# A change to a kernel

A Trainium2 kernel in Tile. Each change is traced through the code before it is run; then its result is given, and at the end why.

## The inputs

From the reference program:

~~~python
D_MODEL = 1024
BATCH = 1
SEQ = 1024
DEPTH = 1
DEC_BATCH = 8
DEC_SEQ = 4
PAST_LEN = 256
PAGE_SIZE = 128
HG_HEADS = 4
HG_DK = 128
HG_DV = 128
HG_WIDTH = HG_HEADS * HG_DV
HG_CHUNK = 64
AT_HEADS = 4
AT_DH = 128
AT_WIDTH = AT_HEADS * AT_DH
IDX_HEADS = 8
IDX_DIM = 64
IDX_SCALE = (IDX_HEADS * IDX_DIM) ** -0.5
TOPK_MAX = 256
Q_BLOCK = 128
D_FF = 4 * D_MODEL
EPS = 1e-6
_WIDTHS = (HG_HEADS * HG_DK, HG_HEADS * HG_DK, HG_WIDTH, HG_WIDTH,
           AT_WIDTH, AT_WIDTH, AT_WIDTH,
           IDX_HEADS * IDX_DIM, IDX_DIM, IDX_HEADS,
           D_MODEL, D_MODEL)
D_IN = sum(_WIDTHS)
kernel_name = "hgrn2_dsa_gated_hybrid_step"
_drawn_inputs = setup_inputs
def setup_inputs(seed: int = 0) -> dict:
    key = jax.random.key(seed)
    ks = jax.random.split(key, 24)
    n_pages = PAST_LEN // PAGE_SIZE
    n_used = DEC_BATCH * n_pages
    n_phys = n_used + n_used // 4
    nrm = lambda k, shape, s: jax.random.normal(k, shape, jnp.float32) * s
    page_table = jax.random.permutation(ks[0], n_phys)[:n_used].reshape(DEC_BATCH, n_pages).astype(jnp.int32)
    return {
        "x_prompt": nrm(ks[1], (BATCH, SEQ, D_MODEL), 1.0),
        "x_sample": nrm(ks[2], (DEC_BATCH, DEC_SEQ, D_MODEL), 1.0),
        "cache_k": nrm(ks[3], (DEPTH, n_phys, PAGE_SIZE, AT_HEADS, AT_DH), 1.0),
        "cache_v": nrm(ks[4], (DEPTH, n_phys, PAGE_SIZE, AT_HEADS, AT_DH), 1.0),
        "cache_idx_k": nrm(ks[5], (DEPTH, n_phys, PAGE_SIZE, IDX_DIM), 1.0),
        "state_hgrn": nrm(ks[6], (DEPTH, DEC_BATCH, HG_HEADS, HG_DK, HG_DV), 0.3),
        "page_table": page_table,
        "lb_logits": nrm(ks[7], (DEPTH + 1, HG_HEADS * HG_DK), 0.5),
        "w_in": nrm(ks[8], (DEPTH, D_MODEL, D_IN), D_MODEL ** -0.5),
        "hg_norm": 1.0 + nrm(ks[9], (DEPTH, HG_DV), 0.01),
        "w_a": nrm(ks[10], (DEPTH, HG_WIDTH, D_MODEL), HG_WIDTH ** -0.5),
        "w_b": nrm(ks[11], (DEPTH, AT_WIDTH, D_MODEL), AT_WIDTH ** -0.5),
        "w_o": nrm(ks[12], (DEPTH, D_MODEL, D_MODEL), D_MODEL ** -0.5),
        "norm1": 1.0 + nrm(ks[13], (DEPTH, D_MODEL), 0.01),
        "norm2": 1.0 + nrm(ks[14], (DEPTH, D_MODEL), 0.01),
        "w_up": nrm(ks[15], (DEPTH, D_MODEL, D_FF), D_MODEL ** -0.5),
        "w_down": nrm(ks[16], (DEPTH, D_FF, D_MODEL), D_FF ** -0.5),
        "norm_f": 1.0 + nrm(ks[17], (D_MODEL,), 0.01),
    }
def setup_inputs(seed=0):
    import zlib
    import numpy as np
    out = dict(_drawn_inputs(seed))
    spreads = {}
    factors = {'hg_norm': 8.0, 'norm1': 4.258, 'norm2': 6.559, 'norm_f': 5.688}
    for name, (base, spread) in spreads.items():
        noise = np.random.default_rng([zlib.crc32(name.encode()), seed]).standard_normal(out[name].shape)
        drawn = base * np.exp(spread * noise) if base else spread * noise
        out[name] = __import__('jax').numpy.asarray(drawn.astype(out[name].dtype))
    for name, factor in factors.items():
        out[name] = (out[name] * factor).astype(out[name].dtype)
    return out
~~~

## The kernel

This version passes the check below. Parts that the changes do not touch are left out, as marked.

~~~python
import collections
import itertools
from contextlib import ExitStack
import concourse.bass as bass
import concourse.tile as tile
from concourse import mybir
from concourse.masks import make_identity
from concourse._compat import with_exitstack
F32 = mybir.dt.float32
F32R = mybir.dt.float32r
BF16 = mybir.dt.bfloat16
I32 = mybir.dt.int32
AF = mybir.ActivationFunctionType
ALU = mybir.AluOpType
AX = mybir.AxisListType
PSUM = bass.MemoryType.PSUM
D = 1024
NP = 1024
NS = 32
T = NP + NS
CH = 352
NCH = 3
NTB = 9
EPS = 1e-6
NEG = -1.0e30
LOW = -3.0e38
IDX_SCALE = 512 ** -0.5
AT_SCALE = 128 ** -0.5
TOPK = 256
TOPK_S = 65
TOPK_GROUPS = (((7, 2), True), ((6,), True), ((5, 4, 3), False))
LEVELS = (64, 32, 16, 8, 4, 2, 1)
N_UNITS = 26
DOTS_S, DOTS_L = "sstts", "sstsstss"
CUTS = (0, 352, 704, 1056)
GROUPS, FIRST_W = ((0,), (1,), (2,), (3, 4), (5, 6), (7, 8)), 2
TH, TC = 528, 264
ORDER = ("P1", "P2", "P6", "P5", "P7", "P4", "P3")
NU, NPAIR = 16, 14
CUT = ((0, 2, 6, 10, 14), (0, 3, 7, 11, 14), (0, 4, 8, 12, 14), (0, 4, 8, 12, 14))
JOBS = [("up", i, 0, 4) for i in range(NU)] + [("down", m, CUT[m][r], CUT[m][r + 1]) for r in range(4) for m in range(4)]
NJ = len(JOBS)
TAKE = {p: (NU - 1, NU - 1, NU, NU + 1)[p] if p < 4 else max(j for j in range(NU, NJ) if JOBS[j][2] <= p - 4 < JOBS[j][3])
        for p in range(NPAIR)}
SEVEN = [(0, "P1")] + [(j + (q == "P1"), q) for j in range(NJ) for q in ("P2", "P6", "P5", "P7", "P1", "P4", "P3")
                       if not (j == NJ - 1 and q == "P1")]
PT_ON_V = ((4, 4), (5, 4), (6, 4), (7, 4))
SEQ = "Q0 L G G Q1 G G G G G G Q2 G G P A1 A0 q3 S G1 k1 G1 A2 G1 G1 G1 G1 A3 E"
PUMP, PUMP_A, WAIT_S = 6, (1, 1, 2), 2
RING_O, RING_G = 2, 4
C_HQ, C_HF, C_HI, C_HOG, C_AQ, C_AK, C_AV, C_IQ, C_IK, C_GA, C_GB = (
    0, 512, 1024, 1536, 2048, 2560, 3072, 3584, 4096, 4168, 5192)
class Ring:
    def __init__(self, units, n):
        self.units = units
        self.ids = [units.free.popleft() for _ in range(n)]
        self.i = 0
    def get(self, shape, dtype, name):
        u = self.ids[self.i % len(self.ids)]
        self.i += 1
        return self.units.pool.tile(shape, dtype, name=name, tag=f"u{u}", bufs=1)
    def close(self):
        self.units.free.extend(self.ids)
class Units:
    def __init__(self, pool, n):
        self.pool = pool
        self.free = collections.deque(range(n))
        self.owner = {}
    def get(self, shape, dtype, name, late=False):
        u = self.free.pop() if late else self.free.popleft()
        t = self.pool.tile(shape, dtype, name=name, tag=f"u{u}", bufs=1)
        self.owner[id(t)] = (u, t)
        return t
    def put(self, *tiles):
        for t in tiles:
            self.free.append(self.owner.pop(id(t))[0])
@with_exitstack
def hybrid_step(ctx: ExitStack, tc, x_prompt, x_sample, cache_k, cache_v, cache_idx_k, state_hgrn,
                page_table, lb_logits, w_in, hg_norm, w_a, w_b, w_o, norm1, norm2, w_up, w_down,
                norm_f, y_prompt, y_sample, k_prompt, v_prompt, idxk_prompt, state_prompt,
                k_sample, v_sample, idxk_sample, state_sample, dbg=None):
    nc = tc.nc
    dbg = dbg or {}
    cst = ctx.enter_context(tc.tile_pool(name="cst", bufs=1))
    big = ctx.enter_context(tc.tile_pool(name="big", bufs=1))
    wp = ctx.enter_context(tc.tile_pool(name="wp", bufs=2))
    sm = ctx.enter_context(tc.tile_pool(name="sm", bufs=1))
    up = ctx.enter_context(tc.tile_pool(name="up", bufs=1))
    psum = ctx.enter_context(tc.tile_pool(name="psum", bufs=2, space=PSUM))
    U = Units(up, N_UNITS)
    def ps_g(name):
        return psum.tile([128, 512], F32, name=name, tag="g", bufs=2)
    def ps_t(name):
        return psum.tile([128, 512], F32, name=name, tag="t", bufs=2)
    def ps_s(name):
        return psum.tile([128, 2, 512], F32, name=name, tag="s", bufs=2)
    def col(ap2d, n):
        return ap2d.rearrange("o (k p) -> p (o k)", p=128)
    ident = cst.tile([128, 128], F32, name="ident")
    make_identity(nc, ident)
    ones = cst.tile([128, 128], F32, name="ones")
    nc.vector.memset(ones, 1.0)
    xT_d = tc.dram_tile([8, 128, T], F32, name="xT_d")
    sg_d = tc.dram_tile([2, 8, 128, T], F32, name="sg_d")
    q_d = tc.dram_tile([NS, 4, 128], F32, name="q_d")
    o_d = tc.dram_tile([4, 128, T], F32, name="o_d")
    hh = big.tile([128, 8, T], F32R, name="hh", tag="hh")
    hl = big.tile([128, 8, T], F32R, name="hl", tag="hl")
    def wload(rows, c0, nk, m, name):
        raw = wp.tile([128, nk, m], F32, name=name + "r", tag="wr", bufs=1)
        nc.sync.dma_start(raw, rows[:, c0:c0 + m].rearrange("(k p) m -> p k m", p=128))
        wh = wp.tile([128, nk, m], F32R, name=name + "h", tag="wh", bufs=2)
        wl = wp.tile([128, nk, m], F32R, name=name + "l", tag="wl", bufs=2)
        with tc.high_priority():
            nc.scalar.copy(wh, raw)
            nc.vector.tensor_tensor(wl, raw, wh.bitcast(F32), op=ALU.subtract)
        return wh, wl
    def gemm3(ps, ws, xs):
        n = len(ws)
        for k in range(n):
            (wh, wl), (xh, xl) = ws[k], xs[k]
            nc.tensor.matmul(ps, wh, xh, start=(k == 0), stop=False)
            nc.tensor.matmul(ps, wh, xl, start=False, stop=False)
            nc.tensor.matmul(ps, wl, xh, start=False, stop=(k == n - 1))
    def proj(c0, m, name, evac, after=None, w=None):
        wh, wl = w or wload(w_in[0], c0, 8, m, name)
        for c, (a, b) in enumerate(zip(CUTS, CUTS[1:])):
            sl = slice(a, b)
            ps = ps_g(name)[:m, :b - a]
            gemm3(ps, [(wh[:, k, :], wl[:, k, :]) for k in range(8)],
                  [(hh[:, k, sl], hl[:, k, sl]) for k in range(8)])
            with tc.high_priority():
                evac(ps, sl, c)
            if after:
                after()
    def proj_two(ms):
        for c, (a, b) in enumerate(zip(CUTS, CUTS[1:])):
            sl = slice(a, b)
            for name, evac, (wh, wl) in ms:
                ps = ps_g(name)[:, :b - a]
                gemm3(ps, [(wh[:, k, :], wl[:, k, :]) for k in range(8)],
                      [(hh[:, k, sl], hl[:, k, sl]) for k in range(8)])
                with tc.high_priority():
                    evac(ps, sl, c)
    def rstd_of(ss, n, scale, name):
        rt = sm.tile([128, 3, 9], F32, name=name, tag="rs", bufs=2)
        v, r, t = (rt[:ss.shape[0], a, :n] for a in range(3))
        nc.vector.tensor_scalar(v, ss, scale, EPS, op0=ALU.mult, op1=ALU.add)
        nc.scalar.activation(r, v, AF.Sqrt)
        nc.vector.reciprocal(r, r)
        nc.vector.scalar_tensor_tensor(t, r, -0.5, r, op0=ALU.mult, op1=ALU.mult)
        nc.vector.tensor_tensor(t, t, v, op=ALU.mult)
        nc.vector.scalar_tensor_tensor(r, t, 1.5, r, op0=ALU.add, op1=ALU.mult)
        return r
    def bcast_cols(ps, rcol, n, name):
        dg = sm.tile([128, 128], F32, name=name, tag="dg", bufs=2)
        nc.vector.tensor_scalar(dg[:n, :n], ident[:n, :n], rcol, None, op0=ALU.mult)
        nc.tensor.matmul(ps, ones[:n, :], dg[:n, :n], start=True, stop=True)
    g1 = U.get([128, 1024], F32, "g1")
    nc.gpsimd.dma_start(g1, bass.AP(tensor=norm1.tensor, offset=norm1.offset, ap=[[0, 128], [1, D]]))
    def tok(tb):
        n = 128 if tb < 8 else NS
        return n, slice(tb * 128, tb * 128 + n)
    zc = cst.tile([128, 1], F32, name="zc")
    nc.scalar.activation(zc, ones[:, 0:1], AF.Sqrt)
    hr = Ring(U, 6)
    xts = []
    first_w = None
    for grp in GROUPS:
        ss = sm.tile([128, 3], F32, name="ssx", tag="ssx", bufs=3)
        if 8 in grp:
            nc.vector.memset(ss, 1.0)
        hts = []
        for a, tb in enumerate(grp):
            n, cs = tok(tb)
            xt = U.get([128, 1024], F32, "xt")
            src = x_prompt[0, cs, :] if tb < 8 else x_sample.rearrange("s q d -> (s q) d")
            if tb < 2:
                for e, q_ in enumerate((nc.sync, nc.scalar)):
                    q_.dma_start(xt[:, e * 512:(e + 1) * 512], src[:, e * 512:(e + 1) * 512])
            else:
                nc.sync.dma_start(xt[:n], src)
            ht = hr.get([128, 1024], F32, "ht")
            nc.scalar.activation(ht[:n], xt[:n], AF.Square, accum_out=ss[:n, a:a + 1])
            xts.append(xt)
            hts.append(ht)
        if not first_w and grp[-1] >= FIRST_W:
            first_w = [wload(w_in[0], C_HI, 8, 128, "whi"), wload(w_in[0], C_HOG, 8, 128, "whog")]
        rs = rstd_of(ss[:, :len(grp)], len(grp), 1.0 / D, "rsx")
        for a, tb in enumerate(grp):
            n, cs = tok(tb)
            ht = hts[a]
            nc.vector.scalar_tensor_tensor(ht[:n], xts[tb][:n], rs[:n, a:a + 1], g1[:n], op0=ALU.mult, op1=ALU.mult)
            pst = ps_s("hTp")
            pv = pst.rearrange("p a (b c) -> p (a b) c", c=128)
            for k in range(8):
                nc.tensor.transpose(pv[:, k, :n], ht[:n, k * 128:(k + 1) * 128], ident[:n, :n])
            nc.scalar.copy(hh[:, :, cs], pv[:, :, :n])
            nc.vector.tensor_tensor(hl[:, :, cs], pv[:, :, :n], hh[:, :, cs].bitcast(F32), op=ALU.subtract)
    U.put(g1)
    hr.close()
    nc.vector.tensor_scalar(zc, rs[:, 0:1], 0.0, None, op0=ALU.mult)
    idr = cst.tile([128, 128], F32, name="idr")
    nc.vector.tensor_scalar(idr, ident, zc, None, op0=ALU.add)
    for tb in range(NTB):
        n, cs = tok(tb)
        xT = U.get([128, 8, 128], F32, "xT")
        for k0 in (0, 4):
            pst = ps_t("xTp")
            for k in range(4):
                nc.tensor.transpose(pst[:, k * 128:k * 128 + n], xts[tb][:n, (k0 + k) * 128:(k0 + k + 1) * 128],
                                    idr[:n, :n])
            nc.scalar.copy(xT[:, k0:k0 + 4, :n], pst.rearrange("p (k t) -> p k t", k=4)[:, :, :n])
        U.put(xts[tb])
        nc.gpsimd.dma_start(xT_d[:, :, cs].rearrange("k p t -> p k t"), xT[:, :, :n])
        U.put(xT)
    g2 = cst.tile([128, 8], F32, name="g2")
    nc.gpsimd.dma_start(g2, col(norm2, 8))
    gn = cst.tile([128, 1], F32, name="gn")
    nc.gpsimd.dma_start(gn, hg_norm.rearrange("o p -> p o"))
    lbl = cst.tile([128, 2, 4], F32, name="lbl")
    nc.sync.dma_start(lbl, lb_logits.rearrange("r (h p) -> p r h", p=128))
    lbt = cst.tile([128, 4, 4], F32, name="lbt")
    lb, oml, lm, ls = lbt[:, 0, :], lbt[:, 1, :], lbt[:, 2, :], lbt[:, 3, :]
    nc.vector.tensor_scalar(lbl, lbl, zc, None, op0=ALU.add)
    nc.vector.tensor_tensor(lm, lbl[:, 0, :], lbl[:, 1, :], op=ALU.max)
    nc.vector.tensor_tensor(lb, lbl[:, 0, :], lm, op=ALU.subtract)
    nc.vector.tensor_tensor(oml, lbl[:, 1, :], lm, op=ALU.subtract)
    nc.scalar.activation(lbt[:, 0:2, :], lbt[:, 0:2, :], AF.Exp)
    nc.vector.tensor_tensor(ls, lb, oml, op=ALU.add)
    nc.vector.reciprocal(ls, ls)
    nc.vector.tensor_tensor(lb, lb, ls, op=ALU.mult)
    nc.vector.tensor_scalar(lb, lb, 1.1e-19, None, op0=ALU.max)
    nc.vector.tensor_tensor(oml, oml, ls, op=ALU.mult)
    trip = cst.tile([128, 256], BF16, name="trip")
    nc.gpsimd.memset(trip, 0.0)
    nc.gpsimd.affine_select(trip[:, 128:], trip[:, 128:], pattern=[[-1, 128]], compare_op=ALU.is_ge,
                            fill=NEG, base=0, channel_multiplier=1)
    mk_u = U.get([128, T], I32, "mk_u")
    smask = mk_u[:, :T // 2].bitcast(BF16)
    lmask = mk_u[:, T // 2:T // 2 + 448].rearrange("p (l t) -> p l t", t=64)
    pm = U.get([128, T], F32, "pm")
    pen_s = pm[:, 0:288]
    vs_t = pm[:32, 288:800].rearrange("p (h d) -> p h d", h=4)
    p2_ = pm[:, 800:992].bitcast(BF16)
    nc.gpsimd.memset(smask, 1.0)
    nc.gpsimd.memset(smask[:, :NP].rearrange("p (c t) -> p c t", t=128)[:, :, 0:1], 0.0)
    nc.gpsimd.memset(smask[:, NP:].rearrange("p (c t) -> p c t", t=4)[:, :, 0:1], 0.0)
    pidx = cst.tile([128, 1], I32, name="pidx")
    nc.gpsimd.iota(pidx, pattern=[[0, 1]], base=0, channel_multiplier=1)
    scr = U.get([128, T], I32, "scr")
    tix = scr[:, 0:64]
    nc.gpsimd.iota(tix, pattern=[[1, 64]], base=0, channel_multiplier=0)
    for li, B in enumerate(LEVELS):
        lg = B.bit_length() - 1
        t1 = scr[:, 64 * (li + 1):64 * (li + 2)]
        pp = sm.tile([128, 2], I32, name="pp", tag="pp", bufs=2)
        nc.vector.tensor_scalar(pp[:, 0:1], pidx, lg + 1, None, op0=ALU.logical_shift_right)
        nc.vector.tensor_scalar(pp[:, 1:2], pidx, 2 * B - 1, None, op0=ALU.bitwise_and)
        nc.vector.tensor_scalar(pp[:, 1:2], pp[:, 1:2], float(B), 1000.0, op0=ALU.is_gt, op1=ALU.mult)
        nc.vector.tensor_tensor(pp[:, 0:1], pp[:, 0:1], pp[:, 1:2], op=ALU.add)
        nc.vector.tensor_scalar(t1, tix, lg, None, op0=ALU.logical_shift_right)
        nc.vector.tensor_tensor(lmask[:, li, :], t1, pp[:, 0:1].to_broadcast([128, 64]), op=ALU.is_equal)
    rep = cst.tile([32, 4, 32], F32, name="rep")
    nc.vector.tensor_copy(rep, ident[:32, :32][:, None, :].to_broadcast([32, 4, 32]))
    blk8 = cst.tile([32, 8], F32, name="blk8")
    sp4 = scr[:32, 512:576].rearrange("p (a b) -> p a b", a=2)
    pen_n = cst.tile([32, 32], F32, name="pen_n")
    nc.vector.tensor_scalar(sp4[:, 0, 0:1], pidx[:32], 2, None, op0=ALU.logical_shift_right)
    nc.vector.tensor_scalar(sp4[:, 1, :], tix[:32, :32], 2, None, op0=ALU.logical_shift_right)
    nc.vector.tensor_tensor(blk8, tix[:32, :8], sp4[:, 0, 0:1].to_broadcast([32, 8]), op=ALU.is_equal)
    nc.vector.tensor_tensor(pen_n, sp4[:, 1, :], sp4[:, 0, 0:1].to_broadcast([32, 32]), op=ALU.is_equal)
    nc.gpsimd.affine_select(pen_n, pen_n, pattern=[[-1, 32]], compare_op=ALU.is_ge, fill=0.0, base=0,
                            channel_multiplier=1)
    nc.vector.tensor_scalar(pen_n, pen_n, -1.0, -NEG, op0=ALU.add, op1=ALU.mult)
    U.put(scr)
    ptb = cst.tile([128, 16], I32, name="ptb")
    nc.gpsimd.dma_start(ptb, bass.AP(tensor=page_table.tensor, offset=page_table.offset,
                                     ap=[[0, 128], [1, 16]]))
    ids = cst.tile([128, 16], I32, name="ids")
    nc.vector.tensor_scalar(ids, ptb, 128.0, None, op0=ALU.mult)
    nc.vector.tensor_tensor(ids, ids, pidx.to_broadcast([128, 16]), op=ALU.add)
    ck_rows = cache_k.rearrange("a n p h d -> (a n p) (h d)")
    cv_rows = cache_v.rearrange("a n p h d -> (a n p) (h d)")
    ci_rows = cache_idx_k.rearrange("a n p d -> (a n p) d")
    def gather(dst, rows, j):
        nc.gpsimd.indirect_dma_start(out=dst, out_offset=None, in_=rows,
                                     in_offset=bass.IndirectOffsetOnAxis(ap=ids[:, j:j + 1], axis=0))
    ATs = [cst.tile([128, 32], F32, name=f"ATs{i}") for i in range(2)]
    AT = U.get([128, 8, 128], F32, "AT")
    nc.gpsimd.memset(AT, 0.0)
    for a in ATs:
        nc.gpsimd.memset(a, 0.0)
    er = Ring(U, 3)
    Qls = U.get([128, 2, T // 2], F32, "Qls")
    gates = [(w, j) for w in range(2) for j in range(8)]
    def gate_tile(after=None):
        w, j = gates.pop(0)
        def ev(ps, sl, c):
            gst = sm.tile([128, CH], F32, name="gst", tag="c352", bufs=2)
            nc.scalar.copy(gst, ps)
            nc.scalar.dma_start(sg_d[w, j][:, sl], gst)
        proj((C_GA, C_GB)[w] + j * 128, 128, "wgt", ev, after)
    def tail(h, pov, pos, sil):
        so = sm.tile([128, 9], F32, name="so", tag="so", bufs=2)
        nc.vector.memset(so, 1.0)
        sq = sm.tile([128, 128], F32, name="sq", tag="dg", bufs=2)
        for c in range(8):
            nc.scalar.activation(sq, pov[:, c, :], AF.Square, accum_out=so[:, c:c + 1])
        os_ = sm.tile([128, 2, NS], F32, name="os_", tag="os_", bufs=2)
        nc.scalar.copy(os_[:, 0, :], pos[:, :32])
        nc.vector.tensor_tensor(os_[:, 1, :], os_[:, 0, :], os_[:, 0, :], op=ALU.mult)
        psr = ps_t("oss")
        nc.tensor.matmul(psr[:NS, 0:1], os_[:, 1, :], ones[:, 0:1], start=True, stop=True)
        nc.vector.tensor_copy(so[:NS, 8:9], psr[:NS, 0:1])
        rs = rstd_of(so, 9, 1.0 / 128, "rso")
        on = U.get([128, 8, 128], F32, "on")
        nc.vector.tensor_tensor(on, pov, rs[:, :8][:, :, None].to_broadcast([128, 8, 128]), op=ALU.mult)
        psb = ps_s("oT")
        pbv = psb.rearrange("p a (b c) -> p (a b) c", c=128)
        for c in range(8):
            nc.tensor.transpose(pbv[:, c, :], on[:, c, :], ident)
        U.put(on)
        psb2 = ps_t("orbs")
        bcast_cols(psb2[:, :NS], rs[:NS, 8:9], NS, "dgo")
        o = U.get([128, T], F32, f"o{h}")
        nc.vector.scalar_tensor_tensor(o[:, :NP], psb.rearrange("p a b -> p (a b)"), gn, sil[:, :NP],
                                       op0=ALU.mult, op1=ALU.mult)
        nc.vector.scalar_tensor_tensor(o[:, NP:], os_[:, 0, :], gn, psb2[:, :NS], op0=ALU.mult, op1=ALU.mult)
        nc.vector.tensor_tensor(o[:, NP:], o[:, NP:], sil[:, NP:], op=ALU.mult)
        U.put(sil)
        nc.gpsimd.dma_start(o_d[h], o)
        U.put(o)
    tails = []
    for h in range(4):
        vT = U.get([128, T], F32, "vT")
        def ev_og(ps, sl, c):
            sg_ = sm.tile([128, CH], F32, name="sgo", tag="c352", bufs=2)
            sg_ = sg_[:, :sl.stop - sl.start]
            nc.scalar.activation(sg_, ps, AF.Sigmoid)
            nc.vector.tensor_tensor(sil[:, sl], ps, sg_, op=ALU.mult)
        def ev_i(ps, sl, c):
            nc.scalar.copy(vT[:, sl], ps)
        if h == 0:
            sil = U.get([128, T], F32, "sil")
            proj_two([("whi", ev_i, first_w[0]), ("whog", ev_og, first_w[1])])
        else:
            proj(C_HI + h * 128, 128, "whi", ev_i)
        vk = U.get([128, 8, 128], F32, "vk")
        vks = sm.tile([32, 128], F32, name="vks", tag="s128", bufs=2)
        def to_tok(srcT, dst, dst_s):
            pst = ps_s("tokp")
            pv = pst.rearrange("p a (b c) -> p (a b) c", c=128)
            for tb in range(8):
                nc.tensor.transpose(pv[:, tb, :], srcT[:, tb * 128:(tb + 1) * 128], ident)
            nc.scalar.copy(dst, pv)
            pq = ps_t("toks")
            nc.tensor.transpose(pq[:32, :128], srcT[:, NP:], ident)
            nc.vector.tensor_copy(dst_s, pq[:32, :128])
        to_tok(vT, vk, vks)
        U.put(vT)
        if tails:
            tail(*tails.pop())
        if h:
            sil = U.get([128, T], F32, "sil")
            proj(C_HOG + h * 128, 128, "whog", ev_og)
        q = U.get([128, T], F32, "q")
        proj(C_HQ + h * 128, 128, "whq", lambda ps, sl, c: nc.scalar.copy(q[:, sl], ps))
        b = U.get([128, T], F32, "b")
        kk = U.get([128, T], F32, "kk")
        def ev_f(ps, sl, c):
            nc.scalar.activation(b[:, sl], ps, AF.Sigmoid)
            nc.scalar.activation(kk[:, sl], ps, AF.Sigmoid, scale=-1.0)
        proj(C_HF + h * 128, 128, "whf", ev_f)
        nc.vector.tensor_scalar(b, b, oml[:, h:h + 1], lb[:, h:h + 1], op0=ALU.mult, op1=ALU.add)
        nc.vector.tensor_scalar(kk, kk, oml[:, h:h + 1], None, op0=ALU.mult)
        nc.scalar.activation(b, b, AF.Ln)
        nc.vector.tensor_tensor_scan(b, smask, b, 0.0, op0=ALU.mult, op1=ALU.add)
        kp = U.get([128, T], F32, "kp")
        bp = b[:, :NP].rearrange("p (c t) -> p c t", t=128)
        bs = b[:, NP:].rearrange("p (c t) -> p c t", t=4)
# ... lines 382 to 387 left out
        KT = U.get([128, 8, 128], F32, "KT")
        KTs = sm.tile([32, 128], F32, name="KTs", tag="s128", bufs=2)
# ... lines 390 to 393 left out
        S = U.get([128, 8, 128], F32, "S")
# ... lines 395 to 424 left out
        d0 = sm.tile([128, 2, NS], F32, name="d0", tag="os_", bufs=2)[:, 0, :16]
# ... lines 426 to 429 left out
        for li, B in enumerate(LEVELS):
            n = T if B <= 2 else NP
            E = er.get([128, T], F32, "E")
# ... lines 433 to 450 left out
            def mov(c0, c1, B=B, qv=qv, Ql=Ql):
                return Ql[:, c0 // 2:c1 // 2] if B > 1 else qv[:, c0 // 2:c1 // 2, 1, 0]
# ... lines 453 to 505 left out
    for t0, t1_ in ((0, 5), (5, 9)):
        ps = ps_t("tkp")
        for tb in range(t0, t1_):
            n = 128 if tb < 8 else NS
            nc.tensor.transpose(ps[:n, (tb - t0) * 72:(tb - t0 + 1) * 72],
                                ikT[:72, tb * 128:tb * 128 + n], ident[:72, :72])
        m = min(t1_, 8) - t0
        nc.vector.tensor_copy(tk[:, t0:t0 + m, :].rearrange("p a b -> p (a b)"), ps[:, :m * 72])
# ... lines 514 to 517 left out
    iw = cst.tile([128, 9, 8], F32, name="iw")
    nc.vector.tensor_scalar(iw[:, :8, :], tk[:, :8, 64:72], IDX_SCALE, None, op0=ALU.mult)
    nc.vector.tensor_scalar(iw[:NS, 8, :], tk[:NS, 8, 64:72], IDX_SCALE, None, op0=ALU.mult)
    kis = cst.tile([64, NS], F32, name="kis")
# ... lines 522 to 531 left out
        def ev(ps, sl, c, j=j, sk=sk, ql_=ql_):
            for e in range(2):
                pp_ = slice(e * 64, e * 64 + 64)
                nc.scalar.copy(sk[e][pp_, sl], ps[pp_])
                nc.vector.tensor_tensor(ql_[pp_, sl], ps[pp_], sk[e][pp_, sl].bitcast(F32), op=ALU.subtract)
            if c == 2:
                nc.scalar.copy(qis[:, j, :], ps[:, CH - NS:])
# ... lines 539 to 547 left out
    SC = {i: t[:, o:o + (i + 1) * 128] for i, (t, o) in sct.items()}
    rr = Ring(U, 3)
    for i in range(2, 8):
        L = (i + 1) * 128
# ... lines 552 to 586 left out
    def sample_select():
# ... lines 588 to 639 left out
        if "sco" in dbg:
            nc.sync.dma_start(dbg["sco"], sco)
        for rnd in range(8):
            m8 = sm.tile([32, 8], F32, name="m8", tag="m8", bufs=2)
# ... lines 644 to 647 left out
        m8 = sm.tile([32, 8], F32, name="m8", tag="m8", bufs=2)
# ... lines 649 to 660 left out
        if "pen_s" in dbg:
            nc.sync.dma_start(dbg["pen_s"], pen_s)
    p76 = U.get([128, 2048], BF16, "p76", late=True)
    p543 = U.get([128, 2048], BF16, "p543", late=True)
    pen_units = [p76, p543]
    PEN = {0: trip[:, 128:], 1: trip, 2: p2_, 3: p543[:, 1408:1920], 4: p543[:, 768:1408], 5: p543[:, :768],
# ... lines 667 to 669 left out
    def topk_steps(blocks, gname, on_act):
        nb = len(blocks)
        k = float(TOPK)
        st = cst.tile([128, 6, nb], I32, name="bst" + gname)
        tkf = cst.tile([128, 7, nb], F32, name="tkf" + gname)
# ... lines 675 to 677 left out
        def count(s, op, out):
            for a, i in enumerate(blocks):
                L = (i + 1) * 128
                nc.vector.tensor_scalar(jkD[:, 0, :L], SC[i], s if isinstance(s, float) else s[:, a:a + 1], 0.0,
                                        op0=op, op1=ALU.add, accum_out=out[:, a:a + 1])
        def signs(src):
            for a, i in enumerate(blocks):
                nc.scalar.activation(jkA[:, 0, :(i + 1) * 128], src(i), AF.Sign, bias=thr[:, a:a + 1],
                                     accum_out=cnt[:, a:a + 1])
            nc.vector.tensor_tensor(ge, cnt, kn, op=ALU.is_ge)
# ... lines 688 to 731 left out
        for a, i in enumerate(blocks):
            L = (i + 1) * 128
# ... lines 734 to 747 left out
    def pump(n):
        for _ in range(n):
            while topk:
                g_ = topk.popleft()
                try:
                    next(g_)
                except StopIteration:
                    continue
                topk.append(g_)
                break
    qsT = cst.tile([128, 4, NS], F32, name="qsT")
    ksT = cst.tile([128, 4, NS], F32, name="ksT")
    aos = cst.tile([128, 128], F32, name="aos")
    late = cst.tile([128, 1], F32, name="late")
    def attn_head(h, qT, kT, vt):
        for i in range(8):
            L = (i + 1) * 128
# ... lines 765 to 771 left out
            mx = sm.tile([128, 4], F32, name="mx", tag="mx", bufs=3)
# ... lines 773 to 790 left out
    def softmax_rows(s_, mx):
        nc.vector.tensor_scalar(mx[:, 1:2], mx[:, 0:1], -AT_SCALE, None, op0=ALU.mult)
        nc.scalar.activation(s_, s_, AF.Exp, bias=mx[:, 1:2], scale=AT_SCALE, accum_out=mx[:, 2:3])
        nc.vector.reciprocal(mx[:, 3:4], mx[:, 2:3])
        nc.vector.tensor_scalar(s_, s_, mx[:, 3:4], None, op0=ALU.mult)
    def sample_scores():
        s_ = su[:, 512:800]
        sT = su[:, 0:256].rearrange("p (a t) -> p a t", a=2)
        def fetch(i):
            qb = rq.get([128, 2, 512], F32, "qb")
            nc.gpsimd.dma_start(qb.rearrange("p a b -> p (a b)"),
                              q_d[i * 2:i * 2 + 2].rearrange("q h d -> (q h d)")[None, :].to_broadcast([128, 1024]))
            if i % 2 == 0:
                kpg.append(rk.get([128, 2, 512], F32, "kpg"))
                for pg in range(2):
                    gather(kpg[-1][:, pg, :], ck_rows, i + pg)
            return qb
# ... lines 808 to 832 left out
        mx = sm.tile([128, 4], F32, name="mx", tag="mx", bufs=3)
# ... lines 834 to 851 left out
        def fetch(s):
            raw[s] = (rv if s % 2 else rp).get([128, 2, 512], F32, "vpg")
            for pg in range(2):
                gather(raw[s][:, pg, :], cv_rows, 2 * s + pg)
        def part(s):
            vh, vl = rk.get([128, 2, 512], F32R, "vsh"), rq.get([128, 2, 512], F32R, "vsl")
            nc.scalar.copy(vh, raw[s])
            nc.vector.tensor_tensor(vl, raw[s], vh.bitcast(F32), op=ALU.subtract)
            parts[s] = vh, vl
# ... lines 861 to 894 left out
    def q_rows(h, ps_):
        psq = ps_("qsp")
        nc.tensor.transpose(psq[:NS, :128], qsT[:, h, :], ident)
        qts = sm.tile([32, 128], F32, name="qts", tag="s128", bufs=2)
        with tc.high_priority():
            nc.scalar.copy(qts, psq[:NS, :128])
        nc.sync.dma_start(q_d[:, h, :], qts)
    def q_of(h):
        qT = U.get([128, T], F32, "qT")
        proj(C_AQ + h * 128, 128, "waq", lambda ps, sl, c: nc.scalar.copy(qT[:, sl], ps))
        pump(PUMP)
        nc.scalar.copy(qsT[:, h, :], qT[:, NP:])
        if h == 3:
            q_rows(3, ps_g)
        return qT
    def kv_of(h, after=None):
# ... lines 911 to 915 left out
        kts = sm.tile([32, 128], F32, name="kts", tag="s128", bufs=2)
# ... lines 917 to 929 left out
    def qkv(h):
        kv = kv_of(h)
        return (q_of(h),) + kv
    QKV, q3, sample = [], None, iter(())
    def sample_pump(n):
        for _ in range(n):
            next(sample, None)
    def merge():
        ma = big.tile([128, 8, T], F32, name="ma", tag="hl")
        sgr = Ring(U, 3)
        orr = Ring(U, RING_O)
        for c in range(NCH):
            sl = slice(c * CH, (c + 1) * CH)
            for a2 in range(2):
                or_ = orr.get([128, 2, CH], F32, "or")
                nc.sync.dma_start(or_, o_d[a2 * 2:a2 * 2 + 2, :, sl].rearrange("a p t -> p a t"))
                for a in range(2):
                    with tc.high_priority():
# ... lines 948 to 985 left out
    def branch(wy, xs, w, name, evac, sgr):
        for j2 in range(4):
            yh, yl = wload(wy, j2 * 256, 4, 256, name)
            for jj in range(2):
                j = j2 * 2 + jj
                sg_ = sgr.get([128, T], F32, name + "sg")
                nc.sync.dma_start(sg_, sg_d[w, j])
                nc.scalar.activation(sg_, sg_, AF.Sigmoid, scale=late if w == 0 and j < 2 else 1.0)
                ms = slice(jj * 128, (jj + 1) * 128)
# ... lines 995 to 1001 left out
    def ev_a(j, sl, c, sg_, py):
        nc.vector.tensor_tensor(ma[:, j, sl], py, sg_, op=ALU.mult)
# ... lines 1004 to 1008 left out
    AO = [a[0] for a in QKV]
    mh = big.tile([128, 8, T], F32R, name="mh", tag="hh")
# ... lines 1011 to 1018 left out
    M = [None] * 8
    def ev_b(j, sl, c, sg_, py):
        if c == 0:
            M[j] = (mh[:, j, :], U.get([128, T], F32R, f"ml{j}"))
        mt = sm.tile([128, CH], F32, name="mt", tag="c352b", bufs=2)
        nc.vector.tensor_tensor(mt, py, sg_, op=ALU.mult)
        nc.vector.tensor_tensor(mt, mt, ma[:, j, sl], op=ALU.add)
        nc.scalar.copy(M[j][0][:, sl], mt)
        nc.vector.tensor_tensor(M[j][1][:, sl], mt, M[j][0][:, sl].bitcast(F32), op=ALU.subtract)
# ... lines 1028 to 1037 left out
    h2a = big.tile([128, 8, 2, TH], F32R, name="h2a", tag="hl")
    OPS = {}
    def rb_chunk(psb, sl):
        nc.tensor.matmul(psb, ones, sqs[:, sl], start=True, stop=True)
        v = sm.tile([128, CH], F32, name="v2", tag="c352", bufs=2)
        t = sm.tile([128, CH], F32, name="t2", tag="c352b", bufs=2)
        r = sqs[:, sl]
        nc.vector.tensor_scalar(v, psb, 1.0 / D, EPS, op0=ALU.mult, op1=ALU.add)
        nc.scalar.activation(r, v, AF.Sqrt)
        nc.vector.reciprocal(r, r)
        nc.vector.scalar_tensor_tensor(t, r, -0.5, r, op0=ALU.mult, op1=ALU.mult)
        nc.vector.tensor_tensor(t, t, v, op=ALU.mult)
        nc.vector.scalar_tensor_tensor(r, t, 1.5, r, op0=ALU.add, op1=ALU.mult)
    def split(dst, src, sl):
        nc.scalar.copy(dst[:, 0, sl], src)
        nc.vector.tensor_tensor(dst[:, 1, sl], src, dst[:, 0, sl].bitcast(F32), op=ALU.subtract)
    def combine(kp, h0, h1, dst):
        for c in range(2):
            sl = slice(c * TC, (c + 1) * TC)
            lo, hi = sl, slice(TH + c * TC, TH + (c + 1) * TC)
            ta = sm.tile([128, CH], F32, name="ta", tag="c352", bufs=2)[:, :TC]
            tb_ = sm.tile([128, CH], F32, name="tb", tag="c352b", bufs=2)[:, :TC]
# ... lines 1060 to 1070 left out
    def w_raw(j, h):
# ... lines 1072 to 1076 left out
        else:
            r = wp.tile([128, 4, 256], F32, name="w1r", tag="wr", bufs=1)
        if kind == "up":
            src = w_up[0][h * 512:(h + 1) * 512, i * 256:(i + 1) * 256].rearrange("(k p) m -> p k m", p=128)
        else:
            src = w_down[0][k0 * 256:k1 * 256, i * 256:(i + 1) * 256].rearrange("(k e p) m -> e p k m", e=2, p=128)[h]
        nc.sync.dma_start(r[:, :k1 - k0], src)
        raw.setdefault(j, []).append(r)
    X1 = {}
    raw = {}
    for j in (0, 4, 1, 5, 2, 6, 3, 7):
# ... lines 1088 to 1094 left out
        for c in range(NCH):
# ... lines 1096 to 1103 left out
            else:
                sq = sm.tile([128, CH], F32, name="sq1", tag="c352", bufs=2)
                nc.scalar.activation(sq, x1[:, sl], AF.Square)
                nc.gpsimd.tensor_tensor(sqs[:, sl], sqs[:, sl], sq, op=ALU.add)
        nc.sync.dma_start(x1_d[j], x1)
        if j == 7:
            for t in M:
# ... lines 1111 to 1116 left out
            h2b = big.tile([128, 8, 2, TH], F32R, name="h2b", tag="hh")
# ... lines 1118 to 1135 left out
    def parts(j):
        n = JOBS[j][3] - JOBS[j][2]
        a11, a21, a12, a22 = (raw[j][h][:, :n, e * 128:(e + 1) * 128] for h in range(2) for e in range(2))
        return {"P1": a11, "P2": a12, "P6": s12[:, 1, :n], "P5": s12[:, 0, :n], "P7": a21, "P4": a22, "P3": a12,
                "a21": a21}
    def w_sum(j, n):
        p = parts(j)
        o, x, y, op = (("P5", "a21", "P4", ALU.add), ("P6", "P5", "P1", ALU.subtract),
                       ("P7", "P1", "a21", ALU.subtract), ("P3", "P2", "P6", ALU.subtract))[n]
        with tc.high_priority():
            nc.vector.tensor_tensor(p[o], p[x], p[y], op=op)
    def w_split(g):
        j, q = SEVEN[g]
        n = JOBS[j][3] - JOBS[j][2]
        if g % 6 < 4:
            w = wp.tile([128, 2, 4, 128], F32R, name="w" + q, tag=("wl", "wh")[g % 6 // 2], bufs=2)
        else:
            w = wus.get([128, 2, 4, 128], F32R, "w" + q)
        src = parts(j)[q]
        with tc.high_priority():
            nc.scalar.copy(w[:, 0, :n], src)
            nc.vector.tensor_tensor(w[:, 1, :n], src, w[:, 0, :n].bitcast(F32), op=ALU.subtract)
        W[g] = w
# ... lines 1159 to 1167 left out
    def bank(j, q, c):
        if q in ("P1", "P6", "P7", "P4"):
            if (j, 0) not in BANK:
                t = ps_s("pua")
                BANK[j, 0] = [t[:, e, :TC] for e in range(2)]
            return BANK[j, 0][c]
        k = 1 if q == "P2" else 2
        if (j, k) not in BANK:
            BANK[j, k] = [(ps_g("pub") if k == 1 else ps_t("puc"))[:, :TC] for _ in range(2)]
        return BANK[j, k][c]
    def product(g, c, ks):
        j, q = SEVEN[g]
        ps = bank(j, q, c)
        sl = slice(c * TC, (c + 1) * TC)
        k0, k1 = JOBS[j][2:]
        for k in ks:
            x, w = OPS[(k0 + k) % 4, q], W[g]
            for n_, (a, b) in enumerate(((0, 0), (0, 1), (1, 0))):
                nc.tensor.matmul(ps, w[:, a, k], x[:, b, sl], start=(q in "P1P2P5" and k == n_ == 0),
                                 stop=(k == k1 - k0 - 1 and n_ == 2), skip_group_check=True)
    def relu2(j, e, sl, scaled):
        t = hd[j][e][:, sl]
        if not scaled:
            nc.vector.scalar_tensor_tensor(t, t, 0.0, rb2[:, sl], op0=ALU.max, op1=ALU.mult)
        nc.scalar.activation(t, t, AF.Square)
    def op_load(p, q):
        o = OPS[p % 4, q]
        nc.sync.dma_start(o[:, 1].bitcast(F32), hc_d[p, ORDER.index(q)])
    def op_split(p, q):
        o = OPS[p % 4, q]
        nc.scalar.activation(o[:, 0], o[:, 1].bitcast(F32), AF.Copy, scale=hold)
        nc.vector.tensor_tensor(o[:, 1], o[:, 1].bitcast(F32), o[:, 0].bitcast(F32), op=ALU.subtract)
    def combos(i):
# ... lines 1201 to 1205 left out
        for q, src in (("P5", tt[:, 0]), ("P6", tt[:, 1]), ("P7", h0[:, HI])):
            nc.sync.dma_start(dst[q], src)
        for c, tag in enumerate(("c352", "c352b")):
            sl = slice(c * TC, (c + 1) * TC)
            t4 = sm.tile([128, CH], F32, name="t4", tag=tag, bufs=2)[:, :TC]
            nc.vector.tensor_tensor(t4, h1[:, sl], tt[:, 1, sl], op=ALU.subtract)
            nc.sync.dma_start(dst["P4"][:, sl], t4)
    def last_w(m2):
        r = wp.tile([128, 4, 256], F32, name="wdr", tag="wr", bufs=1)
        nc.sync.dma_start(r, w_down[0, NPAIR * 256:, m2 * 256:(m2 + 1) * 256].rearrange("(k p) m -> p k m", p=128))
        wh, wl = (U.get([128, 4, 256], F32R, n_) for n_ in ("wdh", "wdl"))
        nc.scalar.copy(wh, r)
        nc.vector.tensor_tensor(wl, r, wh.bitcast(F32), op=ALU.subtract)
        return wh, wl
# ... lines 1220 to 1224 left out
    LO, HI = slice(0, TH), slice(TH, T)
    late_ops = collections.defaultdict(list)
    hold = None
    def ones_after(eng, src):
        one = sm.tile([128, 1], F32, name="one", tag="one", bufs=4)
        eng.tensor_scalar(one, src, 1.0, 1.0, op0=ALU.max, op1=ALU.min)
        return one
    for g, (j, q) in enumerate(SEVEN):
# ... lines 1233 to 1271 left out
        if kind == "up":
            if q in ("P2", "P7", "P4", "P3"):
                e, sl = {"P2": (0, LO), "P7": (1, HI), "P4": (1, LO), "P3": (0, HI)}[q]
                relu2(j, e, sl, q == "P4")
                if i >= NPAIR and q in ("P4", "P3"):
                    nc.sync.dma_start(hid_d[2 * (i - NPAIR) + e], hd[j][e])
                elif i < NPAIR and q != "P3":
                    nc.sync.dma_start(hc_d[i, ORDER.index({"P2": "P1", "P7": "P3", "P4": "P2"}[q])], hd[j][e][:, sl])
            if q == "P3" and i < NPAIR:
                combos(i)
# ... lines 1282 to 1291 left out
        elif q in ("P4", "P3"):
            e = int(q == "P4")
            nc.gpsimd.dma_start(x1_d[2 * i + e], hd[j][e], accum_op=ALU.add)
            if j >= NJ - 4 and q == "P3":
# ... lines 1296 to 1299 left out
                for m in back:
                    X1[m] = U.get([128, T], F32, f"x1_{m}")
                    (nc.sync if m >= 4 else nc.gpsimd).dma_start(X1[m], x1_d[m])
                if j == NJ - 3:
                    HD = [tuple(h2b[:, 4 * a + e].rearrange("p a t -> p (a t)") for a in range(2)) for e in range(4)]
                    for e in range(4):
                        nc.sync.dma_start(HD[e][1].bitcast(F32), hid_d[e])
                    U.free.append(y1.ids.pop())
                    y1.i = 0
# ... lines 1309 to 1321 left out
    nf = U.get([128, 1024], F32, "nf")
    nc.gpsimd.dma_start(nf, bass.AP(tensor=norm_f.tensor, offset=norm_f.offset, ap=[[0, 128], [1, D]]))
    def final(tb):
        n = 128 if tb < 8 else NS
        cs = slice(tb * 128, tb * 128 + n)
        if tb == 4:
            hf = [ps_t("yTa"), ps_t("yTb")]
        else:
# ... lines 1330 to 1334 left out
        ss = sm.tile([128, 2], F32, name="ssx", tag="ssx", bufs=3)
# ... lines 1336 to 1341 left out
        for e in range(2):
            fs = slice(e * 512, (e + 1) * 512)
            nc.vector.scalar_tensor_tensor(y[:n, fs], hf[e][:n], rs, nf[:n, fs], op0=ALU.mult, op1=ALU.mult)
        dst = y_prompt[0, cs, :] if tb < 8 else y_sample.rearrange("s q d -> (s q) d")
        nc.sync.dma_start(dst, y[:n])
        U.put(y)
    def down(wh, wl, ms, HD, x1, sl):
        ps = ps_g("pd")[:, :sl.stop - sl.start]
        gemm3(ps, [(wh[:, k, ms], wl[:, k, ms]) for k in range(4)],
              [(HD[k][0][:, sl], HD[k][1][:, sl]) for k in range(4)])
        with tc.high_priority():
            nc.vector.tensor_tensor(x1[:, sl], x1[:, sl], ps, op=ALU.add)
    for t0, t1_, tbs in ((0, 512, (0, 1, 2, 3)), (768, T, (6, 7, 8)), (512, 768, (4, 5))):
        for m in range(8):
            down(*ws[m // 2], slice((m % 2) * 128, (m % 2 + 1) * 128), HD, X1[m], slice(t0, t1_))
        for tb in tbs:
            final(tb)
_INS = ['x_prompt', 'x_sample', 'cache_k', 'cache_v', 'cache_idx_k', 'state_hgrn', 'page_table',
        'lb_logits', 'w_in', 'hg_norm', 'w_a', 'w_b', 'w_o', 'norm1', 'norm2', 'w_up', 'w_down', 'norm_f']
_OUTS = [((1, 1024, 1024), 'float32'), ((8, 4, 1024), 'float32'), ((1, 1, 1024, 4, 128), 'float32'),
         ((1, 1, 1024, 4, 128), 'float32'), ((1, 1, 1024, 64), 'float32'), ((1, 1, 4, 128, 128), 'float32'),
         ((1, 8, 4, 4, 128), 'float32'), ((1, 8, 4, 4, 128), 'float32'), ((1, 8, 4, 64), 'float32'),
         ((1, 8, 4, 128, 128), 'float32')]
def kernel(**inputs):
# ... lines 1366 to 1372 left out
    for name in _INS:
# ... lines 1374 to 1377 left out
        args.append(nc.dram_tensor(f"in_{name}_dram", a.shape, _mybir.dt.from_np(a.dtype), kind="ExternalInput").ap())
    for i, (shape, dtype) in enumerate(_OUTS):
        dt = _mybir.dt.from_np(_np.dtype(dtype))
        args.append(nc.dram_tensor(f"out_{i}_dram", shape, dt, kind="ExternalOutput").ap())
# ... lines 1382 to 1386 left out
~~~

## The check

Each version is built for the chip and then run in the instruction-level simulator with its race detector on. The run must end, and the outputs must be finite and agree with the reference within bounds. A version can fail by a data race, a semaphore race, a deadlock, NaN or inf, wrong values, a read of memory that it has not written, or a refusal by the build. The simulator fills memory that was never written with NaN and refuses most reads of bytes that still belong to an earlier tile. Tile gives a tile its slot at its first write; tiles of one tag take their slots in the order in which the code first writes them, while other ready work may be reordered; a deadlock over slots is found when the kernel is built.

## Change 1, to the kernel above

~~~diff
--- before.py
+++ after.py
@@ -157,7 +157,6 @@
         nc.vector.tensor_scalar(dg[:n, :n], ident[:n, :n], rcol, None, op0=ALU.mult)
         nc.tensor.matmul(ps, ones[:n, :], dg[:n, :n], start=True, stop=True)
     g1 = U.get([128, 1024], F32, "g1")
-    nc.gpsimd.dma_start(g1, bass.AP(tensor=norm1.tensor, offset=norm1.offset, ap=[[0, 128], [1, D]]))
     def tok(tb):
         n = 128 if tb < 8 else NS
         return n, slice(tb * 128, tb * 128 + n)
@@ -178,6 +177,8 @@
             if tb < 2:
                 for e, q_ in enumerate((nc.sync, nc.scalar)):
                     q_.dma_start(xt[:, e * 512:(e + 1) * 512], src[:, e * 512:(e + 1) * 512])
+                if tb == 1:
+                    nc.scalar.dma_start(g1, bass.AP(tensor=norm1.tensor, offset=norm1.offset, ap=[[0, 128], [1, D]]))
             else:
                 nc.sync.dma_start(xt[:n], src)
             ht = hr.get([128, 1024], F32, "ht")
~~~

### Trace

1. Hunk 1 removes the g1 load on the gpsimd queue, directly after `g1 = U.get([128, 1024], F32, "g1")`. Hunk 2 adds the same load on the scalar queue inside the `tb < 2` branch, under `if tb == 1`. Buffers touched: g1 (a `u` tag, one unit, 4 KiB per partition) and DRAM norm1 as source. No PSUM bank, shape or tag changes.

2. Does g1 get written before its first read? GROUPS is `((0,), (1,), (2,), (3, 4), ...)`. Trip one has grp=(0,): the inner loop loads xt for tb 0, squares it, then `rs = rstd_of(...)`, and then the second inner loop runs `nc.vector.scalar_tensor_tensor(ht[:n], xts[tb][:n], rs[:n, a:a + 1], g1[:n], ...)` for tb=0. Trip two has grp=(1,): only there is `tb == 1` met and the new load traced. So in code order the read of g1 for tb 0 precedes the only write of g1.

3. Could the two be in one group, so that the load comes first? The first group is `(0,)` alone, with the second loop nested in the same `for grp` body at the same level as `rs = ...`. The second loop for grp (0,) therefore completes its tracing before grp (1,) begins. The order in step 2 stands.

4. Could Tile reorder the write ahead of the read? Dependencies are tracked from access history in program order: RAW, WAR and WAW. The read of g1 traced first and the DMA write traced second form a WAR edge, so the DMA must wait for the read. Reordering of ready work cannot lift the DMA over that edge.

5. What does the read of g1 meet? g1 is the first `U.get`, taking u0 by `popleft`. Tile gives a slot at the first write. At the read for tb 0 the tile has no writer. Either the builder objects to a tile read that was never written or has no slot, or the read reaches unwritten bytes. Unit u0 has no earlier tile: `hr = Ring(U, 6)` takes u1 to u6, and xt for tb 0 takes u7. `Units.get` only creates the tile object; it writes nothing. So there are no earlier contents of any kind, and under the simulator memory never written is NaN.

6. Which category comes first? The stated rule is that slot assignment happens at the first write, and here the first access is a read. A read before any write means a tile without an address at that instruction; if the builder lets it through, the simulator's bytes there are NaN, never written by anything. In both readings the root is a read of memory never written. The printed lines do not show the text of any builder message. A stop at the read itself precedes NaN reaching an output.

7. Could a deadlock arise over the slot? u0 is taken with bufs=1, and the only tile of that tag until `U.put(g1)` is g1. `U.put(g1)` appends u0 after the loop. If the slot is given at the DMA in trip two, the scheduler might hold the trip-one read for a slot while the WAR edge holds the DMA for the read. That is a cycle of scheduling only if reads wait for slots; the stated rule ties the slot to the first write and does not say that an unwritten tile's read waits. A refused read remains the more direct consequence.

8. The DMA itself: issued from ACT, plain fp32 to fp32, no transpose, cast or accumulate. The Trainium skill's DMA page allows plain copies from SP or ACT through HWDGE, and the source may repeat by a step of 0. Destination is 128 partitions by 1024 elements, so the operand is legal. Descriptor count: 128 rows of 4 KiB, about 8 per engine, far below 65,535.

9. Neighbours on the scalar queue: the second half of xt for tb 1 precedes it, and the Square for tb 1 follows. If the DMA must wait on the tb 0 vector read, that read depends on the tb 0 Square and Sqrt, both earlier on ACT. No cycle among those.

10. Trips from tb 1 onward find g1 written, since the load is traced in the first inner loop of grp (1,) and the read in the second; only tb 0 is affected.

11. Weighing: the tb 0 read before the load is certain on every schedule, because program order fixes the dependency direction. The forecast is failure by a read of memory never written, with deadlock or a NaN report as lesser alternatives.

Verdict before the run: it reads memory that it has not written, or goes out of bounds (chance of passing: 3 in 100).

### Result

The version read memory that it had not written, or went out of bounds.

~~~text
RuntimeError: Attempt to read data for sbuf tensor g1_88 (id: 10) accessed memory that's uninitialized
~~~

## Trying a fix

Step 2 found this fault, and step 10 its extent. The message's `g1_88` is the tile `g1`, read uninitialized by the multiply for block 0; `if tb == 1` set it off. The load must be traced before the multiply for block 0; testing for block 0 does that in group `(0,)` and keeps it on the scalar queue.

~~~diff
--- before.py
+++ after.py
@@ -178,5 +178,5 @@
                 for e, q_ in enumerate((nc.sync, nc.scalar)):
                     q_.dma_start(xt[:, e * 512:(e + 1) * 512], src[:, e * 512:(e + 1) * 512])
-                if tb == 1:
+                if tb == 0:
                     nc.scalar.dma_start(g1, bass.AP(tensor=norm1.tensor, offset=norm1.offset, ap=[[0, 128], [1, D]]))
             else:
~~~

The load is now traced after both halves of the block 0 `xt` and before the first multiply, so every read of `g1` depends on a full write of its 128 by 1024 elements. It still runs once, from the scalar queue, as a plain fp32 copy into the same unit. No space is added. The small risk left is a second fault hidden by the early stop, since the run ended near the kernel's start. Chance of passing: 96 in 100.

The patched version passed the check.

The run confirms that `g1` is written before its first read and that no second fault was hidden; it was the simulator's run, not a chip's. The patch cures the fault and adds no order beyond the read's need of its data. It gives up one part of the change: the load now stands ahead of the scalar queue's half of the tb 1 `xt`, not behind it. The code shows no other place to mend.

## Why change 1 failed

The deciding rule comes from the stated handling of dependencies: they follow the traced access history. A write traced after a read is held behind that read and cannot feed it. Before the change the load stood directly after `g1 = U.get(...)`, ahead of `for grp in GROUPS`, so every read of the tile followed it.

A chip would be harmed too: by the code's order, tb 0 would be scaled by whatever bytes the slot held before norm1 arrived, spoiling tokens 0 to 127. That is not run.

The trace in hindsight. The forecast was right. Step 2 decided it; step 3 closed one escape, a first group holding both blocks, and step 4 another, the write reordered ahead of the read. Recounted: `hr = Ring(U, 6)` takes units 1 to 6 after g1's unit 0, so the first xt takes unit 7; the load is 128 rows of 4 KiB, 8 per engine over 16 engines.

The result settles the doubt left in steps 5 to 7: the build gave a program, so no slot cycle was found and no builder refusal came, and the simulator stopped at the read before any NaN was reported in an output. Step 7's deadlock was raised as a conditional guess about how an unwritten tile's read is scheduled; it did not occur. Step 6 was too firm that a read before any write means a tile without an address: the read of `g1` reached the simulator, which reports uninitialized memory and no missing address. The patched version keeps the scalar queue and passes, which bears out step 8; it does not test step 9, since the load no longer waits for the tb 0 read. No deciding line was left out.

To carry over. When a one-time load is moved into a loop under an index condition, run the first trip by hand and check that the load is traced before that trip's first read; under Tile a write traced later waits for the read and cannot feed it.
